# A change to a kernel

A Trainium2 kernel in raw Bass. Each change is traced through the code before it is run; then its result is given, and at the end why.

## The inputs

From the reference program:

~~~python
D_MODEL = 2048
BATCH = 1
SEQ = 256
DEPTH = 2
D_MIX = D_MODEL
HEAD_DIM = 128
N_HEADS_A = 8
N_HEADS_B = 8
D_A = N_HEADS_A * HEAD_DIM
D_B = N_HEADS_B * HEAD_DIM
IDX_HEADS = 16
IDX_DIM = 64
TOPK_MAX = 256
Q_BLOCK = 128
RET_CHUNK = 128
N_BUCKETS = 32
MAX_EXACT = 16
MAX_DISTANCE = 128
ROPE_BASE = 10000.0
EPS = 1e-6
IN_SIZES = (D_A, HEAD_DIM, HEAD_DIM, D_A, IDX_HEADS * IDX_DIM, IDX_DIM, IDX_HEADS, D_B, D_B, D_B, D_B)
N_IN = 2 * D_A + 2 * HEAD_DIM + IDX_HEADS * IDX_DIM + IDX_DIM + IDX_HEADS + 4 * D_B
DEPTH_2 = 1
PLE_DIM = 256
D_CONV = D_MODEL // 2
CONV_K = 3
D_REC = D_MODEL // 2
HG_HEAD_DIM = 128
HG_HEADS = D_REC // HG_HEAD_DIM
HG_VDIM = D_REC // HG_HEADS
CHUNK = 64
LB_FLOOR = 1e-30
IN_SPLITS = [D_CONV, D_CONV, D_CONV, D_CONV,
             D_REC, D_REC, D_REC, D_REC,
             D_MODEL, D_MODEL]
IN_COLS = sum(IN_SPLITS)
_drawn_inputs = setup_inputs
def setup_inputs(seed=0):
    out = dict(first_inputs(seed))
    for name, value in second_inputs(seed + 1).items():
        if name != "x":
            out[name + "_2"] = value
    return out
def setup_inputs(seed=0):
    import zlib
    import numpy as np
    out = dict(_drawn_inputs(seed))
    spreads = {}
    factors = {'q_norm_gain': 8.0,
     'k_norm_gain': 8.0,
     'ret_norm_gain': 4.968,
     'norm_mix_g_2': 4.236,
     'hg_norm_g_2': 64.0,
     'ple_norm_g_2': 64.0,
     'final_norm_g_2': 7.743,
     'p_2': 8.0,
     'w_ple_gate_2': 8.0,
     'w_ple_proj_2': 8.0}
    for name, (base, spread) in spreads.items():
        noise = np.random.default_rng([zlib.crc32(name.encode()), seed]).standard_normal(out[name].shape)
        drawn = base * np.exp(spread * noise) if base else spread * noise
        out[name] = __import__('jax').numpy.asarray(drawn.astype(out[name].dtype))
    for name, factor in factors.items():
        out[name] = (out[name] * factor).astype(out[name].dtype)
    return out
~~~

## The kernel

This version passes the check below. Parts that the changes do not touch are left out, as marked.

~~~python
from contextlib import ExitStack, contextmanager
import math
import numpy as np
import concourse.bass as bass
from concourse import mybir
F32 = mybir.dt.float32
F32R = mybir.dt.float32r
BF16 = mybir.dt.bfloat16
I32 = mybir.dt.int32
U8 = mybir.dt.uint8
ALU = mybir.AluOpType
ACT = mybir.ActivationFunctionType
AX = mybir.AxisListType.X
ds = bass.ds
P = 128
D = 2048
S = 256
M = S // P
KT = D // P
DEPTH = 2
HD = 128
NH = 8
# ... lines 23 to 31 left out
CH = 512
# ... lines 33 to 42 left out
GB = VB + DA
N_IN = GB + DA
NCH = N_IN // CH
TAIL = N_IN - NCH * CH
IN2 = 6 * D
# ... lines 48 to 53 left out
C_EPS = C_NB + 1
# ... lines 55 to 67 left out
KPG = P // NB
# ... lines 69 to 73 left out
FRONT = 3
# ... lines 75 to 77 left out
RAW = 4
FRONT_RAW = RAW + 3
EARLY_HOMES = (4, 3, 0, 1, 2)
HOMES = (5, 6, 1, 2, 4, 3, 0)
# ... lines 82 to 87 stand in the diff
    k = np.zeros((P, C_N), np.float32)
    k[:, C_ID:C_ID + P] = np.eye(P)
    r = np.arange(P)
    k[:, C_MASK:C_MASK + P] = (r[None, :] >= r[:, None])
# ... lines 92 to 113 left out
    def __init__(self, eng, sem, start=0):
        self.eng, self.sem, self.n, self.i, self.per, self.base = eng, sem, start, None, 0, 0
    def next(self, more=1):
        self.n += more
        return self.n + self.base if self.i is None else self.i * self.per + (self.base + self.n)
# ... lines 119 to 135 left out
def build(nc, x, c, positions, rel_bias, norm_gain, w_mod, b_mod, w_in, q_norm_gain, k_norm_gain, ret_norm_gain,
# ... lines 137 to 139 left out
    with ctx:
        def sb(name, shape, dt=F32):
            return ctx.enter_context(nc.sbuf_tensor(name, shape, dt))
        def sem(name):
            return ctx.enter_context(nc.semaphore(name))
        xres = sb("xres", [P, M, D])
        ht_hi = sb("ht_hi", [P, KT, S], F32R)
        ht_lo = sb("ht_lo", [P, KT, S], F32R)
        proj = sb("proj", [P, M, 8192])
        raw = sb("raw", [P, RAW, 4, CH])
        w_hi = sb("w_hi", [P, SPL, 2, CH], F32R)
        w_lo = sb("w_lo", [P, SPL, 2, CH], F32R)
# ... lines 152 to 162 left out
        st = sb("st", [P, 64])
# ... lines 164 to 168 left out
        eps = kst[:, C_EPS:C_EPS + 1]
# ... lines 170 to 197 left out
        def xt(k, n=1):
            return proj[:, k // 8, D + k % 8 * S:D + (k % 8 + n) * S]
# ... lines 200 to 241 left out
        def of_outputs(l):
            return lambda k: None if k < NH else v2("ret_norm_gain", l * NH + k - NH)
        def gains(name):
            return lambda k: v2(name, k)
# ... lines 246 to 251 stand in the diff
            return sps[:, j // 4 % 2, :]
        gates = nc.dram_tensor("gates", (DEPTH * KT, P), F32, kind="Internal").ap()
        embedded = nc.dram_tensor("embedded", (S, D), F32, kind="Internal").ap()
        p_in = proj[:, :, 2304:2560]
# ... lines 256 to 262 stand in the diff
        s_vec = sem("s_vec")
        s_pos = sem("s_pos")
        s_rb = sem("s_rb")
        vec_turned = sem("vec_turned")
        vec_ready = sem("vec_ready")
# ... lines 268 to 272 left out
        split_used = sem("split_used")
# ... lines 274 to 383 left out
        p_turned = sem("p_turned")
        p_hi = sem("p_hi")
        p_lo = sem("p_lo")
        x_half = sem("x_half")
# ... lines 388 to 397 stand in the diff
        emb_landed = sem("emb_landed")
        fin_g = sem("fin_g")
        s_out = sem("s_out")
        x_rows = x[0].rearrange("(m p) d -> p m d", p=P)
        out_rows = out[0].rearrange("(m p) d -> p m d", p=P)
# ... lines 403 to 468 left out
        def _(sp):
            free = Seen(sp, raw_read)
            def slot_read(t):
                modulation, count = first_slots[t]
                if modulation:
                    sp.wait_ge(mod_read, count)
                else:
                    sp.wait_ge(raw_read, count)
            def slot_free(t):
                if earlier(t) is not None:
                    slot_read(earlier(t))
                elif first_home(t) == RAW + 1:
                    sp.wait_ge(onehot_ready, 24)
                    sp.wait_ge(keys_spread, 24)
                elif first_home(t) == RAW + 2:
                    sp.wait_ge(onehot_used, 24)
# ... lines 485 to 491 left out
            def vector_rows(name, ap, done):
                o, k = V2[name]
                sp.dma_start(xn[o:o + k, 0, 0, :], ap.rearrange("l (k p) -> (l k) p", p=P)).then_inc(done, 16)
            sp.dma_start(kst[:, :], consts).then_inc(s_const, 16)
# ... lines 496 to 498 left out
            sp.dma_start(xres[:, :, :], x_rows).then_inc(s_x, 16)
            sp.dma_start(vcol[0:96, 0:P], b_mod.rearrange("l (k p) -> (l k) p", p=P)).then_inc(s_vec, 16)
            sp.dma_start(vcol[96:128, 0:P], norm_gain.rearrange("l (k p) -> (l k) p", p=P)).then_inc(s_vec, 16)
# ... lines 502 to 506 left out
            sp.dma_start(xn[o:o + k, 0, 0, :], conv_w_2[0].rearrange("t (k p) -> (t k) p", p=P)).then_inc(s_vec, 16)
            for j in range(2, RAW):
                mod_pair(0, j)
            def pieces(src, col, n, width=CH, kts=4):
                for j in range(RAW):
                    sp.wait_ge(raw_read, free.next(2))
                    sp.dma_start(raw[:, j, 0:kts, 0:width], src(j, col, width)).then_inc(raw_landed[j], 16)
            def land_pair(slot, src):
                sp.wait_ge(raw_read, free.next(2))
                sp.dma_start(raw[:, slot, :, :].rearrange("p (k a) n -> p k (a n)", a=2), src).then_inc(raw_landed[slot], 16)
            def land(slot, src, width=CH):
                sp.wait_ge(raw_read, free.next(2))
                sp.dma_start(raw[:, slot, :, 0:width], src).then_inc(raw_landed[slot], 16)
            def first_weights(i, g):
                t = w_t(i, g)
                slot_free(t)
                sp.dma_start(first_raw(t), full(wi[0])(i, CHUNKS[g] * CH, CH)).then_inc(raw_landed[first_home(t)], 16)
# ... lines 524 to 539 left out
            for l in range(DEPTH):
                for k, g in enumerate(CHUNKS + [NCH] + [0, 1, 2, 3]):
                    if l == 0 and k < FRONT:
                        continue
                    rows, mods = PLAN[l][k]
                    w, width = full(wi[l] if k <= NCH else wo[l]), TAIL if g == NCH else CH
                    for j in range(4):
                        if (l, k, j) == (0, FRONT, 0):
                            slot_read(4 * SLOTS - RAW)
                        land(rows[j], w(j, g * CH, width), width)
                        if 2 * j + 1 in mods:
                            n, q, slot = mods[2 * j + 1]
                            land_pair(slot, wm[n // 6][:, 2 * q:2 * q + 2, n % 6 * 2 * CH:(n % 6 + 1) * 2 * CH])
                if l == 0:
                    for j in range(RAW):
                        sp.wait_ge(raw_read, free.next(2))
                        sp.dma_start(raw[:, j, 0:2, :], wp2[:, :, j * CH:(j + 1) * CH]).then_inc(raw_landed[j], 16)
            sp.dma_start(lvm[:, :, :], levels).then_inc(s_levels, 16)
            for col, n in W2_PARTS:
                with loop(sp, n, {free: 8}) as i:
# ... lines 560 to 563 left out
            with loop(sp, 4, {free: 8}) as i:
                pieces(two, i * CH, CH)
            with loop(sp, 4, {free: 8}) as i:
                pieces(full(wo2), i * CH, CH)
# ... lines 568 to 576 stand in the diff
            pe.sem_inc(turned, 2)
            pe.sem_inc(mod_summed, 2)
            pe.sem_inc(qn_turned, 2)
            pe.sem_inc(hg_turned, 1)
# ... lines 581 to 599 left out
                    pe.wait_ge(turn_lo, t_lo.ahead(2))
            def gemm(turns, halves, group, width=CH, side=None, side_per=None, at=None,
                     ready=None, reads=1, by_rows=False):
                assert turns == 1 or not at
# ... lines 604 to 624 stand in the diff
                            if x == len(halves) - 4:
                                last_by_rows(x)
                            continue
                        buf = (x // group + base) % 2
                        if ready and first:
                            ready(x)
# ... lines 631 to 636 stand in the diff
                                start, stop = x % group == 0 and u == 0, x % group == group - 1 and u == len(kts) - 1
                                o = acc[:, buf, m, 0:width]
                                pe.matmul(o, hi_m, w_hi[:, slot, u, 0:width], start=start, stop=False)
                                pe.matmul(o, hi_m, w_lo[:, slot, u, 0:width], start=False, stop=False)
                                mm = pe.matmul(o, lo_m, w_hi[:, slot, u, 0:width], start=False, stop=stop)
                        mm.then_inc(split_used, 1)
# ... lines 643 to 657 left out
                per = {taken: len(halves) // group, lo: len(halves)}
# ... lines 659 to 667 left out
            def chunk_halves(n):
                return [(h % SPL, (2 * h, 2 * h + 1)) for h in range(8)] * n
# ... lines 670 to 711 left out
            def spread_keys(n):
# ... lines 713 to 716 left out
                for e in range(CH // w):
                    at = P * (g0 + e)
                    mm = pe.matmul(key_cols(n)[:, e * w:(e + 1) * w], key_pick[:, at:at + P], b_t, start=True, stop=True)
                mm.then_inc(keys_spread, 1)
            def look_up(n):
# ... lines 722 to 725 left out
                for e in range(CH // w):
                    for m in range(w // P):
                        c = (n % 4 * (CH // w) + e) * KPG * NH + m * S
                        for b in range(3):
                            mm = pe.matmul(bias_cols(n)[:, c:c + KPG * NH], onehot[:, n % 4, e * w + m * P:e * w + (m + 1) * P],
                                           rb_parts[:, b, :], start=b == 0, stop=b == 2)
                mm.then_inc(onehot_used, 1)
            def mod_slot(i, j):
# ... lines 734 to 737 left out
                for u in range(2):
                    c_col = v2("c", 2 * j + u).broadcast_to([P, 32])
                    for b in range(2):
                        g = 32 * (2 * b + u)
                        mm = pe.matmul(tps[g:g + 32, 1, :], c_col, first_raw(t)[:, 2 * u + b, :], start=j == 0, stop=j == 7)
                mm.then_inc(mod_read, 1)
# ... lines 744 to 746 left out
            def pair_sums():
                m_taken.skip(2)
                pe.wait_ge(mod_ready, m_ready.next())
                for j in range(4):
                    mm = pe.matmul(tps[:, 1, 2 * j:2 * j + 2], mrows[:, j * P:(j + 1) * P], picks, start=True, stop=True)
                mm.then_inc(mod_summed, 2)
# ... lines 753 to 761 left out
            def quarter_half(i, g, h, begin=0, end=4):
# ... lines 763 to 767 left out
                slot = (2 * FRONT * i + 2 * g + h) % SPL
                for u, m in [(u, m) for u in range(2) for m in range(M)][begin:end]:
                    kt = 4 * i + 2 * h + u
                    hi_m, lo_m = (t[:, kt, m * P:(m + 1) * P] for t in (ht_hi, ht_lo))
# ... lines 772 to 774 left out
                    mm = pe.matmul(o, lo_m, w_hi[:, slot, u, :], start=False, stop=kt == KT - 1)
                if end == 4:
                    mm.then_inc(split_used, 1)
            def last_quarter_half(h):
                slot = (2 * FRONT * 3 + h) % SPL
                tiles = [(u, m, 12 + 2 * h + u, slice(m * P, (m + 1) * P)) for u in range(2) for m in range(M)]
                pe.wait_ge(hi_ready, 2 * FRONT * 3 + h + 1)
                for u, m, kt, at in tiles:
                    if m == 0:
                        pe.wait_ge(turn_hi, kt + 1)
# ... lines 785 to 790 left out
                for u, m, kt, at in tiles:
                    mm = pe.matmul(acc[:, 0, m, :], ht_lo[:, kt, at], w_hi[:, slot, u, :], start=False, stop=kt == KT - 1)
                mm.then_inc(split_used, 1)
# ... lines 794 to 1016 left out
            def hgrn_scores(w):
# ... lines 1018 to 1033 left out
                for lv in range(3):
                    h = 64 >> lv
                    for m, c0 in enumerate(at):
                        for s0 in range(0, P, 2 * h):
                            for s in range(s0, s0 + h, 32):
                                n, t = min(h, 32), slice(s0 + h, s0 + 2 * h)
                                mm = pe.matmul(region[m][0][s:s + n, t], wk[:, lv, c0 + s:c0 + s + n],
                                               wk[:, lv, c0 + t.start:c0 + t.stop], start=True, stop=True)
                mm.then_inc(hg_a, 1)
# ... lines 1043 to 1092 left out
                            tr = pe.transpose(tps[:, b, m * P:(m + 1) * P], proj[:, m, col:col + P], ident)
                        tr.then_inc(turned, 1)
            def outputs_ready(x):
                if x < 4:
# ... lines 1097 to 1103 stand in the diff
                        conv_turn(b, u=False)
            for col, n in W2_PARTS:
                if col == GATES:
                    gemm(n // 2, chunk_halves(2), 8, side=hgrn,
                         side_per={s: 2 for s in (hin, hsig, hx1, hx2, hat_r, haxr, hyr)})
                elif col == REC:
                    gemm(n // 2, chunk_halves(2), 8, ready=early_ready, side=late_side(x_columns, x_added))
                else:
                    gemm(n // 2, chunk_halves(2), 8)
            for side in (hgrn_end, None, conv_first, conv_second):
                gemm(1, chunk_halves(2), 8, side=side)
            def mixed(p):
                pe.wait_ge(turn_in, t_in.next(2))
            def mixed_columns(k, m):
                return xn[:, k % 2, m, :]
# ... lines 1119 to 1125 stand in the diff
            gemm(1, chunk_halves(2), 8, side=early_side(8, x_columns, x_mixed))
            gemm(1, chunk_halves(2), 8, ready=early_ready, side=late_side(x_columns, x_mixed))
            gemm(1, chunk_halves(2), 8, by_rows=True)
        @block.scalar
        def _(act):
# ... lines 1131 to 1136 left out
            landed = [Seen(act, s, landed_start(4 * SLOTS - RAW + j)) for j, s in enumerate(raw_landed[:RAW])]
            slot_free = Seen(act, split_used)
            results = Seen(act, split_used, SPL)
            groups = [0]
            t_out = Seen(act, turned, 2)
            def link(ins):
                ins.then_inc(act_link, 1)
                act.wait_ge(act_link, linked.next())
            linked = Seen(act, act_link)
            def split(turns, nh, group, width=CH, halves=2, evac=None, side=None, side_per=None, at=None,
                      prior=None, flush=True, turning=None, scales=None):
                gb = nh // group
                base = groups[0] % 2
                groups[0] += turns * gb
                def take(g, b):
                    act.wait_ge(split_used, results.next(group))
                    evac(g, b)
                def body(t, first):
                    for x in range(nh):
                        j = x // halves % RAW
# ... lines 1157 to 1159 left out
                        if x % halves == 0:
                            act.wait_ge(raw_landed[j], landed[j].next(16))
                        act.wait_ge(split_used, slot_free.next())
                        act.activation(w_hi[:, x % SPL, :, 0:width],
                                       raw[:, j, 2 * (x % halves):2 * (x % halves) + 2, 0:width],
                                       ACT.Copy).then_inc(hi_ready, 1)
# ... lines 1166 to 1169 left out
                        if x % group == min(3, group - 1):
                            g = x // group - 1
                            if evac and not (first and x < group):
                                take(t * gb + g, (g + base) % 2)
                        if first and prior and x == 3:
                            last, n = prior
                            act.wait_ge(split_used, results.next(8))
                            last(n, 1 - base)
# ... lines 1178 to 1189 left out
            def turn_tile(k, scale):
                act.wait_ge(turned, t_out.next())
                act.activation(ht_hi[:, k, :], tps[:, k % 2, 0:S], ACT.Copy, scale=scale).then_inc(turn_hi, 1)
            def layer_pair(p, scales):
# ... lines 1194 to 1196 left out
                else:
# ... lines 1198 to 1200 left out
                    for e in range(2):
                        scale, bias = scales(2 * p + e)
                        r = act.activation(h32[:, p % 2, e, :], tps[:, p % 2, e * S:(e + 1) * S], ACT.Identity,
                                           scale=scale, bias=bias)
                    r.then_inc(formed_a, 1)
                    act.wait_ge(formed_a, p // 2 + 1)
                act.activation(ht_hi[:, 2 * p:2 * p + 2, :], h32[:, p % 2, :, :], ACT.Copy).then_inc(turn_hi, 2)
            def early_pair(p, gain=None):
                act.wait_ge(turned, t_out.next(2))
                for e in range(2):
                    k = 2 * p + e
                    act.activation(ht_hi[:, k, :], tps[:, p % 2, e * S:(e + 1) * S], ACT.Copy,
                                   **({"scale": gain(k)} if gain and gain(k) is not None else {})).then_inc(turn_hi, 1)
# ... lines 1214 to 1222 left out
            def row_square(m, g, at):
                act.activation(proj[:, m, at + g * CH:at + (g + 1) * CH], xres[:, m, g * CH:(g + 1) * CH], ACT.Square,
                               accum_out=st[:, 56 + 4 * m + g:57 + 4 * m + g]).then_inc(squares_ready, 1)
# ... lines 1226 to 1228 left out
            def row_root():
                act.wait_ge(row_summed, rsum.next())
                act.activation(st[:, 2:4], st[:, 0:2], ACT.Sqrt, bias=eps, scale=1.0 / D).then_inc(root_ready, 1)
# ... lines 1232 to 1257 left out
            def turned_rows(k):
                act.wait_ge(xt_turned, k // 2 + 1)
                act.activation(xt(k, 2), tps[:, 0, :], ACT.Copy).then_inc(xt_ready, 1)
            def scaled_rows(i):
                if i == 0:
                    act.wait_ge(rstd_ready, 1)
                for m in range(M):
                    act.activation(xs[:, m, i * CH:(i + 1) * CH], xres[:, m, i * CH:(i + 1) * CH], ACT.Copy,
                                   scale=st[:, 22 + m:23 + m]).then_inc(xs_ready, 1)
            def tiles_high(k):
                act.wait_ge(xt_ready, k // 2 + 1)
                act.wait_ge(columns_ready, k // 4 + 1)
                for e in range(2):
                    scale, bias_col = of_layer(0)(k + e)
# ... lines 1272 to 1279 left out
            act.activation(vcol[:, P + KT:P + NV2], tps[:, 0, P + KT:P + NV2], ACT.Copy).then_inc(vec_ready, 1)
            bias_out(3)
            turned_rows(0)
            def first_half(i, g, h):
# ... lines 1284 to 1286 left out
                act.wait_ge(split_used, slot_free.next())
                act.activation(w_hi[:, (2 * FRONT * i + 2 * g + h) % SPL, :, :], first_raw(t)[:, 2 * h:2 * h + 2, :],
                               ACT.Copy).then_inc(hi_ready, 1)
# ... lines 1290 to 1324 left out
            def embedding_out(t, x, first):
                if first and x in (0, 1):
                    for c in (2 * x, 2 * x + 1):
                        if c == 0:
                            act.wait_ge(rstd_ready, 4)
                        act.activation(xl[:, 0, c * CH:(c + 1) * CH], xres[:, 0, c * CH:(c + 1) * CH], ACT.Copy,
                                       scale=st[:, 22:23]).then_inc(rows_scaled[0], 1)
# ... lines 1332 to 1356 left out
            for l in range(DEPTH):
# ... lines 1358 to 1387 left out
                def squares(a, z):
                    act.wait_ge(acc_taken, first_acc + (6 if a else 7))
                    for m in range(M):
                        for h in range(a, z):
                            r = act.activation(sq[:, (h - a) * HD:(h - a + 1) * HD], proj[:, m, h * HD:(h + 1) * HD], ACT.Square,
                                               accum_out=st[:, 4 + 9 * m + h:5 + 9 * m + h])
# ... lines 1394 to 1413 left out
                def heads(t, x, first):
# ... lines 1415 to 1426 left out
                    if n == 7:
                        for b in range(2):
                            act.wait_ge(max_ready, mx.next())
                            act.activation(lg[:, b, 0:P], lg[:, b, 0:P], ACT.Exp, bias=st[:, 44 + 2 * b:45 + 2 * b],
                                           accum_out=st[:, 48 + 2 * b:49 + 2 * b])
                            act.activation(lg[:, b, P:384], lg[:, b, P:384], ACT.Exp, bias=st[:, 45 + 2 * b:46 + 2 * b],
                                           accum_out=st[:, 49 + 2 * b:50 + 2 * b]).then_inc(probs_ready, 1)
                def retention(u):
                    if u % 4 == 0 and 8 <= u <= 20:
                        for b in range(2):
# ... lines 1437 to 1439 left out
                            for m in range(M):
                                q = C_QG + m * NH + 2 * (u // 4 - 2) + b
                                r = act.activation(ro[:, b, m, :], sps[:, b, m * P:(m + 1) * P], ACT.Copy,
                                                   scale=kst[:, q:q + 1])
# ... lines 1444 to 1455 left out
                def up12(g, b):
                    cut = 0 if g else GB - 12 * CH
# ... lines 1458 to 1465 left out
                else:
                    act.wait_ge(split_used, SPL + 6 * FRONT + 2)
                    down6(0, 0)
                def front_end(t, x, first):
                    if x == 1:
                        act.wait_ge(split_used, SPL + 6 * FRONT + 4)
                        down6(1, 1)
                    index_keys(t, x + 8, first)
                def third(g, b):
                    act.activation(proj[:, :, 4 * CH:5 * CH], sps[:, :, :], ACT.Copy).then_inc(acc_taken, 1)
# ... lines 1476 to 1506 left out
                if l == 0:
# ... lines 1508 to 1515 left out
                    act.wait_ge(x_half, 1)
# ... lines 1517 to 1526 left out
            def hgrn_cross():
                act.wait_ge(hg_a, hga.next())
                act.activation(hax, tps[:, 0, 0:P], ACT.Copy).then_inc(hg_axr, 1)
            def hgrn_squares():
                act.wait_ge(hg_o, hgo.next())
                for m in range(M):
                    act.activation(hy[:, m, :], tps[:, 1, S + m * P:S + (m + 1) * P], ACT.Square,
                                   scale=HD ** -0.5, accum_out=st[:, m:m + 1]).then_inc(hg_ss, 1)
# ... lines 1535 to 1538 left out
            def hgrn(t, x, first):
# ... lines 1540 to 1547 left out
                if n == 5:
# ... lines 1549 to 1551 left out
                    act.activation(hqs[c], tps[:, 0, 0:S], ACT.Copy).then_inc(hg_sig, 1)
# ... lines 1553 to 1564 left out
            def first_columns(t, x, first):
                early_tiles(x, None, True, gains("norm_mix_g_2"))
                row_steps(x, lambda g: act.wait_ge(x_ready, xr.next()), 3 * DEPTH + 1)
# ... lines 1568 to 1580 left out
            def conv_in(b):
                act.wait_ge(cv_turned, cvt.next())
                act.activation(ut[:, b, 2:258], tps[:, b, 0:S], ACT.Copy).then_inc(cv_u, 1)
# ... lines 1584 to 1594 left out
            def outputs(t, x, first):
# ... lines 1596 to 1598 left out
                if first and x in (2, 3, 6, 7):
                    for k in range(2) if x == 2 else range(2, 4) if x == 3 else range(2 * x - 8, 2 * x - 6):
                        act.wait_ge(cv_y, 2 + (NH if k < 4 else NH - 4 + k + 1))
                        act.activation(ht_hi[:, NH + k, :], yp[:, k, :], ACT.Copy).then_inc(ya_hi, 1)
            def conv_evac(pair):
                def evac(g, b):
                    col = pair[g]
                    o = cg2[:, :, col:col + CH] if col < BG else proj[:, :, col - BG:col - BG + CH]
                    scaled_by_row(o, b, ACT.Silu if col >= ZA else ACT.Copy)
# ... lines 1608 to 1615 left out
            def last_inputs(t, x, first):
                early_tiles(x, None, True)
                if x == 10:
                    act.dma_start(emb_in, embedded.rearrange("(m p) d -> p m d", p=P)).then_inc(emb_landed, 16)
# ... lines 1620 to 1622 left out
            def end_square(m, g):
                act.activation(proj[:, m, g * CH:(g + 1) * CH], xres[:, m, g * CH:(g + 1) * CH], ACT.Square, scale=D ** -0.5,
                               accum_out=end_sums[:, m, g:g + 1]).then_inc(end_squares, 1)
            def gate_tiles(t, x, first):
                early_tiles(x, None, True, gains("ple_norm_g_2"))
                row_steps(x, lambda g: act.wait_ge(acc_taken, ngroups + 8 + g + 1), 3 * DEPTH + 2)
                if x == 15:
# ... lines 1630 to 1635 stand in the diff
                    act.wait_ge(x_ready, 2 + 8 + x // 8 + 2)
                    for m in range(M):
                        end_square(m, x // 8 + 1)
            gate_first, gate_last = (to_proj(func=ACT.Sigmoid, base=a, rows=True) for a in (0, 2 * CH))
            split(1, 16, 8, evac=gate_first, side=gate_tiles, flush=False)
# ... lines 1641 to 1659 stand in the diff
            dve.sem_inc(mod_taken, 1)
            dve.sem_inc(turn_lo, 2)
            dve.sem_inc(dots_used, 2)
            dve.sem_inc(y_ready, 2)
# ... lines 1664 to 1667 left out
            def link(ins):
                ins.then_inc(dve_link, 1)
                dve.wait_ge(dve_link, linked.next())
            hi = Seen(dve, hi_ready)
            results = Seen(dve, split_used, SPL)
            groups = [0]
            t_hi, t_lo = Seen(dve, turn_hi), Seen(dve, turn_lo)
            def split(turns, nh, group, width=CH, halves=2, evac=None, side=None, side_per=None, at=None,
                      turning=None, scales=None, prior=None, prior_at=3, flush=True):
                gb = nh // group
                base = groups[0] % 2
                groups[0] += turns * gb
                def take(g, b):
                    dve.wait_ge(split_used, results.next(group))
                    evac(g, b)
                def body(t, first):
                    for x in range(nh):
                        j = x // halves % RAW
# ... lines 1686 to 1693 left out
                        dve.tensor_tensor(w_lo[:, x % SPL, :, 0:width],
                                          raw[:, j, 2 * (x % halves):2 * (x % halves) + 2, 0:width],
                                          w_hi[:, x % SPL, :, 0:width].bitcast(F32), ALU.subtract)\
                           .then_inc(raw_read, 2 // halves)
                        own.skip(2 // halves)
# ... lines 1699 to 1702 left out
                        if x % halves == 0:
# ... lines 1704 to 1706 left out
                        if at and x % 8 in mods:
                            n, q, slot = mods[x % 8]
                            mod_piece(n, q, slot)
                        if evac and x % group == min(3, group - 1) and not (first and x < group):
                            g = x // group - 1
                            take(t * gb + g, (g + base) % 2)
                        if first and prior and x == prior_at:
                            last, n, size = prior
                            dve.wait_ge(split_used, results.next(size))
# ... lines 1716 to 1737 left out
            def layer_scaled(p, scales):
                if p % 2:
# ... lines 1740 to 1742 left out
                    for e in range(2):
                        scale, bias = scales(2 * p + e)
# ... lines 1745 to 1783 left out
            for j, edge in enumerate(EDGES[SIGNS:]):
                dve.wait_ge(clip_ready, j + 1)
                dve.scalar_tensor_tensor(bucket, rel, edge, bucket, ALU.is_ge, ALU.add).then_inc(clip_ready, 1)
            def buckets():
                dve.wait_ge(clip_ready, 1 + len(EDGES) - SIGNS)
                dve.wait_ge(sign_used, SIGNS)
                dve.scalar_tensor_tensor(bucket_b, sps[:, 1, 0:384], 0.5, bucket, ALU.mult, ALU.add).then_inc(buckets_ready, 1)
# ... lines 1791 to 1798 left out
            def mod_piece(n, q, slot):
# ... lines 1800 to 1802 left out
                dve.wait_ge(raw_landed[slot], m_land[slot].next(16))
# ... lines 1804 to 1828 left out
            def row_inverse():
                dve.wait_ge(root_ready, root.next())
                dve.reciprocal(st[:, 22:24], st[:, 2:4]).then_inc(rstd_ready, 1)
# ... lines 1832 to 1865 left out
            def columns(i):
                at = slice(4 * i, 4 * i + 4)
                dve.wait_ge(mod_summed, m_sum.next(2))
                dve.tensor_tensor(modc_pairs[:, :, at], tps[:, 1, 0:8].rearrange("p (k a) -> p a k", a=2), b_pairs[:, :, at],
                                  ALU.add).then_inc(mod_taken, 2)
                dve.wait_ge(mod_taken, 1 + 2 * (i + 1))
                dve.scalar_tensor_tensor(acol[:, at], modc[:, KT + 4 * i:KT + 4 * i + 4], 1.0,
                                         v1("norm_gain", 4 * i, 4), ALU.add, ALU.mult).then_inc(columns_ready, 1)
# ... lines 1874 to 2130 left out
            def first_columns(t, x, first):
                early_tiles(x, None, True, gains("norm_mix_g_2"))
                row_steps(x)
# ... lines 2134 to 2257 left out
            for n, side in enumerate((hgrn_end, None, conv_first, conv_second)):
# ... lines 2259 to 2262 left out
            def merge(g, b):
                e = g % 2
                gt = proj[:, :, ds(6144 - e * 2048 + (g - e) * (CH // 2), CH)]
                dve.tensor_tensor(gt, acc[:, b, :, :], gt, ALU.mult).then_inc(acc_taken, 1)
# ... lines 2267 to 2269 left out
            def add_x(g, b):
                xs = xres[:, :, ds(g * CH, CH)]
                dve.tensor_tensor(xs, acc[:, b, :, :], xs, ALU.add).then_inc(acc_taken, 1)
# ... lines 2273 to 2277 left out
            def weighted(g):
                dve.wait_ge(acc_taken, accs.next())
                e, xs = (a[:, :, g * CH:(g + 1) * CH] for a in (emb_in, xres))
                link(dve.tensor_tensor(e, e, proj[:, :, g * CH:(g + 1) * CH], ALU.mult))
                dve.tensor_tensor(xs, xs, e, ALU.add).then_inc(x_ready, 1)
# ... lines 2283 to 2288 left out
                if x == 5 or x == 13:
                    weighted(x // 8 + 1)
            dve.wait_ge(emb_landed, 16)
            split(1, 16, 8, prior=(add_x, 3, 8), side=gate_columns)
# ... lines 2293 to 2310 stand in the diff
            pool.wait_ge(s_const, 16)
            pool.tensor_copy(key_pick.rearrange("p (k b) -> p k b", b=NB), bc(ident, NB)).then_inc(pick_ready, 1)
            linked = Seen(pool, pool_link)
            def link(ins):
                ins.then_inc(pool_link, 1)
                pool.wait_ge(pool_link, linked.next())
# ... lines 2317 to 2341 left out
            for l in range(DEPTH):
# ... lines 2343 to 2354 left out
                rs9 = st[:, 4:22].rearrange("p (m h) -> p m h", m=M)
# ... lines 2356 to 2366 left out
                with loop(pool, 2, {qnf: 4, lbf: 4}) as i:
                    for n in range(4):
# ... lines 2369 to 2373 left out
                        pool.tensor_tensor(lb_s[:, b, :], bias[:, ds(h, 1), :].rearrange("p a k -> p (a k)"), mb,
                                           ALU.add).then_inc(lb_ready, 1)
# ... lines 2376 to 2390 left out
            def hgrn_scale():
                pool.wait_ge(hg_ss, hss.next(2))
                link(pool.tensor_tensor(st[:, 2:4], st[:, 0:2], eps.broadcast_to([P, M]), ALU.add))
                pool.tensor_tensor(st[:, 4:6], st[:, 2:4], kst[:, C_PW:C_PW + 2], ALU.pow).then_inc(hg_rstd, 1)
# ... lines 2395 to 2451 left out
            for m in range(M):
                pool.wait_ge(end_summed, m + 1)
                pool.tensor_tensor(st[:, 22 + m:23 + m], st[:, m:m + 1], kst[:, C_PW:C_PW + 1], ALU.pow).then_inc(rstd_ready, 1)
# ... lines 2455 to 2470 left out
~~~

## The check

Each version is built for the chip and then run in the instruction-level simulator with its race detector on. The run must end, and the outputs must be finite and agree with the reference within bounds. A version can fail by a data race, a semaphore race, a deadlock, NaN or inf, wrong values, a read of memory that it has not written, or a refusal by the build. The simulator fills memory that was never written with NaN and refuses most reads of bytes that still belong to an earlier tile.

## Change 1, to the kernel above

~~~diff
--- before.py
+++ after.py
@@ -82,6 +82,7 @@
 LATE = 13
 SPL = 4
 TURNS = {p + 1: p for p in range(8)}
+LAST = ((0, 0, 0, CH), (1, 1, 0, CH // 2), (2, 1, CH // 2, CH))
 MOD_AFTER = {1: 1, 7: 2, 10: 3, 13: 4, 16: 5, 19: 6, 22: 7}
 LAYER = NCH + 1 + 4 + 4
 def constants():
@@ -246,6 +247,8 @@
         acc = ctx.enter_context(nc.psum_tensor("acc", [P, 2, M, CH], F32))
         tps = ctx.enter_context(nc.psum_tensor("tps", [P, 2, CH], F32))
         sps = ctx.enter_context(nc.psum_tensor("sps", [P, 2, CH], F32))
+        def last_home(i, buf):
+            return (acc[:, buf, 0, :], acc[:, buf, 1, 0:CH // 2], sps[:, 0, 0:CH // 2])[i]
         def key_cols(j):
             return acc[:, j // 2 % 2, j % 2, :]
         def bias_cols(j):
@@ -256,7 +259,7 @@
         pt_hi, pt_lo = ht_hi[:, 4:6, :], ht_lo[:, 4:6, :]
         emb = proj[:, :, 4096:6144]
         xg = proj[:, :, 2048:2048 + 3 * CH]
-        end_sums = st[:, 44:54].rearrange("p (m g) -> p m g", m=M)
+        end_sums = st[:, 42:54].rearrange("p (m g) -> p m g", m=M)
         emb_in = proj[:, 1, 4096:8192].rearrange("p (m n) -> p m n", m=M)
         s_const = sem("s_const")
         s_x = sem("s_x")
@@ -388,10 +391,11 @@
         formed_a = sem("formed_a")
         formed_d = sem("formed_d")
         gate_ready = sem("gate_ready")
-        rows_done = [sem(f"rows_done{m}") for m in range(M)]
+        act_rows = [sem(f"act_rows{m}") for m in range(M)]
+        dve_rows = [sem(f"dve_rows{m}") for m in range(M)]
         x_scaled = sem("x_scaled")
         rows_scaled = [sem(f"rows_scaled{m}") for m in range(M)]
-        first_rows = sem("first_rows")
+        last_gates = sem("last_gates")
         end_squares = sem("end_squares")
         end_summed = sem("end_summed")
         emb_out = sem("emb_out")
@@ -568,9 +572,16 @@
             with loop(sp, 4, {free: 8}) as i:
                 pieces(full(wg2), i * CH, CH)
             for m in range(M):
-                sp.wait_ge(rows_done[m], 3)
-                sp.dma_start(out_rows[:, m, :], proj[:, m, 0:D]).then_inc(s_out, 16)
-            sp.wait_ge(s_out, 16 * M)
+                def columns(a):
+                    return a.rearrange("p (a b n) -> p a b n", a=2, b=2)
+                sp.wait_ge(dve_rows[m], 1)
+                sp.dma_start(out_rows[:, m, 2 * CH:3 * CH], proj[:, m, 2 * CH:3 * CH]).then_inc(s_out, 16)
+                sp.wait_ge(act_rows[m], 1)
+                sp.dma_start(out_rows[:, m, 0:CH], proj[:, m, 0:CH]).then_inc(s_out, 16)
+                sp.wait_ge(dve_rows[m], 2)
+                sp.wait_ge(act_rows[m], 2)
+                sp.dma_start(columns(out_rows[:, m, :])[:, :, 1, :], columns(proj[:, m, 0:D])[:, :, 1, :]).then_inc(s_out, 16)
+            sp.wait_ge(s_out, 16 * 3 * M)
         @block.tensor
         def _(pe):
             pe.sem_inc(split_used, SPL)
@@ -604,21 +615,27 @@
                 base = taken.n % 2
                 def last_by_rows(n):
                     buf = (n // group + base) % 2
-                    for m in range(M):
+                    for i, (_, m, cut, end) in enumerate(LAST):
                         for x, (slot, kts) in enumerate(halves[n:]):
                             if m == 0:
                                 pe.wait_ge(raw_read, lo.next(reads))
                             for u, kt in enumerate(kts):
                                 hi_m, lo_m = (a[:, kt, m * P:(m + 1) * P] for a in (ht_hi, ht_lo))
-                                o = acc[:, buf, m, 0:width]
-                                pe.matmul(o, hi_m, w_hi[:, slot, u, 0:width], start=False, stop=False)
-                                pe.matmul(o, hi_m, w_lo[:, slot, u, 0:width], start=False, stop=False)
-                                mm = pe.matmul(o, lo_m, w_hi[:, slot, u, 0:width], start=False,
+                                o = last_home(i, buf)
+                                pe.matmul(o, hi_m, w_hi[:, slot, u, cut:end], start=False, stop=False)
+                                pe.matmul(o, hi_m, w_lo[:, slot, u, cut:end], start=False, stop=False)
+                                mm = pe.matmul(o, lo_m, w_hi[:, slot, u, cut:end], start=False,
                                                stop=x == 3 and u == len(kts) - 1)
-                            if m == 1:
-                                mm.then_inc(split_used, 1)
-                        if m == 0:
-                            mm.then_inc(first_rows, 1)
+                        mm.then_inc(last_gates, 1)
+                def last_chunk(x, buf, slot, kts):
+                    for u, kt in enumerate(kts):
+                        for i, (_, m, cut, end) in enumerate(LAST):
+                            hi_m, lo_m = (a[:, kt, m * P:(m + 1) * P] for a in (ht_hi, ht_lo))
+                            o = last_home(i, buf)
+                            pe.matmul(o, hi_m, w_hi[:, slot, u, cut:end], start=x % group == 0 and u == 0, stop=False)
+                            pe.matmul(o, hi_m, w_lo[:, slot, u, cut:end], start=False, stop=False)
+                            mm = pe.matmul(o, lo_m, w_hi[:, slot, u, cut:end], start=False, stop=False)
+                    mm.then_inc(split_used, 1)
                 def body(t, first):
                     for x, (slot, kts) in enumerate(halves):
                         if by_rows and x >= len(halves) - 4:
@@ -631,6 +648,9 @@
                         if x % group == 0:
                             pe.wait_ge(acc_taken, taken.next())
                         pe.wait_ge(raw_read, lo.next(reads))
+                        if by_rows and x >= len(halves) - group:
+                            last_chunk(x, buf, slot, kts)
+                            continue
                         for u, kt in enumerate(kts):
                             for m in range(M):
                                 hi_m, lo_m = (a[:, kt, m * P:(m + 1) * P] for a in (ht_hi, ht_lo))
@@ -1097,7 +1117,7 @@
                     pe.wait_ge(turn_lo, t_lo.ahead(2) - 6 + 2 * x)
                 else:
                     pe.wait_ge(ya_lo, 2 * x - 6)
-            def last_gates(t, x, first):
+            def early_gates(t, x, first):
                 if first and (x == 1 or x == 3):
                     pe.wait_ge(turn_lo, t_lo.ahead(2))
                     for b in range(2):
@@ -1119,7 +1139,7 @@
             def x_mixed(p):
                 if p in (0, 4, 6):
                     pe.wait_ge(acc_taken, mixed_from + (2 if p == 0 else p // 2 + 1))
-            gemm(3, chunk_halves(1), 4, ready=outputs_ready, side=last_gates)
+            gemm(3, chunk_halves(1), 4, ready=outputs_ready, side=early_gates)
             gemm(1, chunk_halves(1), 4, side=early_side(0, mixed_columns, mixed))
             mixed_from = taken.n + 2
             gemm(1, chunk_halves(2), 8, ready=early_ready, side=late_side(mixed_columns, mixed))
@@ -1630,6 +1650,7 @@
                     act.wait_ge(x_ready, 2 + 8 + 1)
                     for m in range(M):
                         act.activation(end_sums[:, m, 4:5], eps, ACT.Copy).then_inc(end_squares, 1)
+                        act.activation(end_sums[:, m, 5:6], eps, ACT.Copy, scale=0.0).then_inc(end_squares, 1)
                         end_square(m, 0)
             def last_rows(t, x, first):
                 if x == 7 or x == 15:
@@ -1641,19 +1662,28 @@
             split(1, 16, 8, evac=gate_last, side=last_rows, prior=(gate_first, 1), flush=False)
             last = (groups[0] - 1) % 2
             at = slice(3 * CH, 4 * CH)
-            for m in range(M):
-                if m == 0:
-                    act.wait_ge(first_rows, 1)
-                else:
-                    act.wait_ge(split_used, results.next(8))
-                act.activation(proj[:, m, at], acc[:, last, m, :], ACT.Sigmoid, scale=st[:, 22 + m:23 + m])\
-                   .then_inc(gate_ready, 1)
-                act.wait_ge(x_half, 2 + m)
-                end_square(m, 3)
+            def last_gate(n, m, cut, end):
+                act.wait_ge(last_gates, n + 1)
+                act.activation(proj[:, m, 3 * CH + cut:3 * CH + end], last_home(n, last), ACT.Sigmoid,
+                               scale=st[:, 22 + m:23 + m]).then_inc(gate_ready, 1)
+            def last_square(n, m, cut, end):
+                act.wait_ge(x_half, 2 + n)
+                o = slice(3 * CH + cut, 3 * CH + end)
+                act.activation(proj[:, m, o], xres[:, m, o], ACT.Square, scale=D ** -0.5,
+                               accum_out=end_sums[:, m, 3 + 2 * (cut > 0):4 + 2 * (cut > 0)]).then_inc(end_squares, 1)
+            def first_columns(m):
                 act.wait_ge(x_scaled, 2)
                 act.wait_ge(rstd_ready, 3 * DEPTH + 3 + m)
-                act.activation(proj[:, m, 0:2 * CH], xg[:, m, 0:2 * CH], ACT.Copy, scale=st[:, 22 + m:23 + m])\
-                   .then_inc(rows_done[m], 1)
+                for g in range(2):
+                    act.activation(proj[:, m, g * CH:(g + 1) * CH], xg[:, m, g * CH:(g + 1) * CH], ACT.Copy,
+                                   scale=st[:, 22 + m:23 + m]).then_inc(act_rows[m], 1)
+            last_gate(*LAST[0])
+            last_square(*LAST[0])
+            first_columns(0)
+            for part in LAST[1:]:
+                last_gate(*part)
+                last_square(*part)
+            first_columns(1)
         @block.vector
         def _(dve):
             dve.sem_inc(raw_read, 8)
@@ -2293,18 +2323,25 @@
             split(1, 16, 8, side=last_rows)
             at = slice(3 * CH, 4 * CH)
             dve.wait_ge(fin_g, 16)
-            for m in range(M):
-                dve.wait_ge(gate_ready, m + 1)
-                link(dve.tensor_tensor(emb_in[:, m, at], emb_in[:, m, at], proj[:, m, at], ALU.mult))
-                dve.tensor_tensor(xres[:, m, at], xres[:, m, at], emb_in[:, m, at], ALU.add).then_inc(x_half, 1)
-                dve.wait_ge(end_squares, 9 + m)
+            def last_weighted(n, m, cut, end):
+                dve.wait_ge(gate_ready, n + 1)
+                o = slice(3 * CH + cut, 3 * CH + end)
+                link(dve.tensor_tensor(emb_in[:, m, o], emb_in[:, m, o], proj[:, m, o], ALU.mult))
+                dve.tensor_tensor(xres[:, m, o], xres[:, m, o], emb_in[:, m, o], ALU.add).then_inc(x_half, 1)
+            def last_columns(m):
+                dve.wait_ge(end_squares, 11 + 2 * m)
                 dve.tensor_reduce(st[:, m:m + 1], end_sums[:, m, :], AX, ALU.add).then_inc(end_summed, 1)
                 dve.wait_ge(x_scaled, 3)
                 dve.wait_ge(rstd_ready, 3 * DEPTH + 3 + m)
                 dve.tensor_scalar(proj[:, m, 2 * CH:3 * CH], xg[:, m, 2 * CH:3 * CH], st[:, 22 + m:23 + m], None, ALU.mult)\
-                   .then_inc(rows_done[m], 1)
+                   .then_inc(dve_rows[m], 1)
                 dve.scalar_tensor_tensor(proj[:, m, at], xres[:, m, at], st[:, 22 + m:23 + m], proj[:, 0, 4096 + 3 * CH:6144],
-                                         ALU.mult, ALU.mult).then_inc(rows_done[m], 1)
+                                         ALU.mult, ALU.mult).then_inc(dve_rows[m], 1)
+            last_weighted(*LAST[0])
+            last_columns(0)
+            for part in LAST[1:]:
+                last_weighted(*part)
+            last_columns(1)
         @block.gpsimd
         def _(pool):
             pool.sem_inc(x_ready, 2)
~~~

### Trace

1. Hunks in order.
   - `LAST` gives three parts of the final gate chunk: row block 0 with columns 0:512, row block 1 with 0:256, row block 1 with 256:512.
   - `last_home` maps them to `acc[:, buf, 0, :]`, `acc[:, buf, 1, 0:256]` and `sps[:, 0, 0:256]`.
   - `end_sums` grows from `st` columns 44:54 to 42:54, six per row block.
   - Semaphores: `rows_done` becomes `act_rows` and `dve_rows`; `first_rows` becomes `last_gates`.
   - SP: three output DMAs per row block, final wait 96.
   - PE: `last_by_rows` runs over three parts, `last_chunk` is new, and the function `last_gates` is renamed `early_gates`.
   - ACT: a zero is written to `end_sums[:, m, 5:6]`; the ending becomes `last_gate`, `last_square` and `first_columns`.
   - DVE: the ending becomes `last_weighted` and `last_columns`, with new `end_squares` thresholds.

2. Are the PSUM homes distinct banks? `acc` is [P,2,2,512] F32, which is four 2 KiB banks. `tps` and `sps` take two each, eight in total. For one `buf`, the three homes are two `acc` banks and bank 0 of `sps`. The Trainium skill's PSUM page states that a starting matmul clears the written bits of the whole bank on the quadrants it writes, so these three groups, open at once on all 128 partitions and each with its own start, need three banks, and they have them.

3. Are the accumulation groups whole? `chunk_halves(2)` has 16 halves and the group is 8.
   - x = 0..7 takes the ordinary path.
   - At x = 8 the code waits on `acc_taken` and `raw_read`, then `x >= len(halves) - group` gives 8 >= 8, so `last_chunk` runs for x = 8..11.
   - At x = 8, u = 0, `start=x % group == 0 and u == 0` is true on the first matmul of each part and false afterwards.
   - At x = 12, `last_by_rows(12)` has buf = (1 + base) % 2, the same as at x = 8. It adds halves 12..15 for part 0, then part 1, then part 2, all with `start=False`.
   - `stop` is set at x == 3, u == 1.
   
   Each part gets 8 halves of two k-tiles, which is all 16. `cut:end` slices w by the part's width, and the output width matches: 512, 256, 256.

4. Are the waits inside the reordered tail right? `if m == 0` holds only for part 0, so `lo.next` is taken four times, once per half 12..15. Their slots are 0..3, all distinct, and nothing refills them later. Parts 1 and 2 read the same slots after that. The count closes.

5. `last_by_rows` no longer increments `split_used`. Who could starve?
   - ACT's `slot_free` starts with `pe.sem_inc(split_used, SPL)`, so half 15 needs half 11 to be finished, and `last_chunk` still increments for 8..11.
   - `gate_last` is taken at x = 11 for halves 0..7.
   - That split has `flush=False`, so it leaves the last group alone.
   - The old closing `results.next(8)` is removed and replaced by `act.wait_ge(last_gates, n + 1)`.
   - DVE's final split has no `evac` and no `prior`.
   
   No printed wait needs the four lost increments.

6. What does the `continue` after `last_chunk` skip? It skips lines 643 to 657, which are left out. The call is `gemm(1, chunk_halves(2), 8, by_rows=True)`, with no side, `at` or `ready`, so a side call there has nothing to run. The printed lines give no sign of other work.

7. Is `sps` bank 0 free at x = 8? The `acc_taken` wait concerns `acc`, so it does not itself name `sps`. Of the printed users of `sps`, bias lookup, retention and `third` lie in the layer loop, and `buckets` runs before it. After that come the whole second block and its gates, whose printed turning uses `tps`. By this gemm PE has waited on `acc_taken` and `turn_lo` increments that ACT and DVE issue long after those reads. Some second-block lines are unseen; nothing printed touches `sps` during the final gemm.

8. Bank conflicts at the end: ACT reads part 0's bank after `last_gates` 1 while PE writes the bank of part 1 or `sps`. It reads part 1's after 2 while PE writes `sps`. It reads `sps` after 3, when PE is finished. The increment sits on the part's last matmul, and the TensorE page says matmuls complete in program order.

9. Is `end_squares` counted correctly? In `gate_tiles` each row block gives the eps copy, the zero copy and `end_square(m, 0)`: 6 in all. `last_rows` gives two at x = 7 and two at x = 15, making 10. `last_square` brings 11, 12, 13. DVE waits for 11 + 2m, that is 11 and 13. Block 0 is complete at 11, and block 1 needs both its parts. The thresholds match.

10. Are all six columns written, with the right sums? Block 0 has columns 0..2 from the squares, 3 from part 0, 4 eps, 5 zero (eps times 0.0). Block 1 has part 1 in column 3, and part 2 in `3 + 2 * (cut > 0)` = 5. Could the zero land after that accumulator? DVE passes `end_squares` 11 in `last_columns(0)` before it gives `x_half` 3 and 4, and part 2's square waits for `x_half` 4. The zero is therefore complete before the square is issued.

11. Do columns 42 and 43 of `st` collide? Printed uses are 0:6, 4:22, 22:24, 44:52 and 56:64. Left-out lines of the layer loop may use 42 or 43, but that loop is over. The final stage's printed statistics use 0:4, 22:24 and 56:64, clear of the new range.

12. Does the ending deadlock?
   - ACT does gate 0, then waits `x_half` 2; the base of 1 comes from the earlier `act.wait_ge(x_half, 1)`. DVE gives 2 after `gate_ready` 1.
   - ACT squares, giving 11. DVE reduces, and Pool writes `st[:, 22]` and raises `rstd_ready`. Both scale block 0.
   - ACT then does gate 1, waits `x_half` 3, gate 2, waits 4; DVE matches with `gate_ready` 2 and 3.
   - `end_squares` 13 releases the second reduction.
   
   Every wait points backwards, so the chain ends.

13. WAR on `st[:, 22 + m]`: gates 1 and 2 scale by column 23, and Pool rewrites column 23 only after `end_summed` 2, which follows `end_squares` 13. Column 22 is likewise rewritten only after gate 0. On `proj[:, 1, at]`, ACT's square of a part follows DVE's read through `x_half`, and DVE's final write follows 13. The two halves of row block 1 do not overlap. DVE's read of its own `xres` result is fenced by `end_squares`, which ACT raises after seeing `x_half`.

14. Outputs: chunk 2 is sent after `dve_rows` 1, chunk 0 after `act_rows` 1. `columns` views 2048 as (2,2,512), and index 1 selects chunks 1 and 3, sent after both semaphores reach 2. Chunk 1 is ACT's second increment and chunk 3 DVE's second. Six DMAs of 16 make 96, and only the full total is awaited. Each new semaphore has a single incrementing engine, which removes the mixed increments of `rows_done`.

15. Names: PE's local `last_gates` would have hidden the semaphore, but it is renamed at both its definition and its use. ACT's `first_columns(m)` rebinds an older `first_columns(t, x, first)`, after the splits that would use that one have been traced. `last` and `last_home` resolve. The extra `link` call only advances `linked`. Operands are legal: PE writes PSUM, ACT reads PSUM and writes SBUF F32.

16. Weighing: no fault was met. The riskiest new access is PE's write of `sps[:, 0, 0:256]`, closed by the `pe.wait_ge(acc_taken, taken.next())` chain, which comes long after the last printed `sps` reader; next is the shared column 5, closed by `act.wait_ge(x_half, 2 + n)`. The forecast is a pass, with the remaining doubt on unseen users of `sps` and of `st` columns 42 and 43.

Verdict before the run: it passes the check (chance of passing: 86 in 100).

### Result

The version passed the check. It also gave the right result on a Trainium2 chip.

## Why change 1 passed

A near version failed with a data race:

~~~text
PsumBankConflict: PSUM bank conflict (core 0): Activation READ(acc) and the earlier PE WRITE(acc) both use PSUM bank 3, partitions 0-31, and nothing orders them: the earlier instruction is PE instruction #8945 and engine Activation is only synchronized with PE instructions through #8921.
Prior Instruction I-10418 :  PE Matmult out=[dt.float32@acc_set+1792:[[2048, 128], [1, 256]]] in=[dt.float32r@w_hi_set+3840:[[4096, 128], [1, 256]], dt.float32r@ht_lo_set+3968:[[4096, 128], [1, 128]]] start_tensor_calc=False stop_tensor_calc=True tile_size=(128, 128) tile_position=(0, 0)  update:S[last_gates]++1
[cut]
~~~

From that version to this one:

~~~diff
--- before.py
+++ after.py
@@ -248,4 +248,6 @@
         tps = ctx.enter_context(nc.psum_tensor("tps", [P, 2, CH], F32))
         sps = ctx.enter_context(nc.psum_tensor("sps", [P, 2, CH], F32))
+        def last_home(i, buf):
+            return (acc[:, buf, 0, :], acc[:, buf, 1, 0:CH // 2], sps[:, 0, 0:CH // 2])[i]
         def key_cols(j):
             return acc[:, j // 2 % 2, j % 2, :]
@@ -614,5 +616,5 @@
                 def last_by_rows(n):
                     buf = (n // group + base) % 2
-                    for m, cut, end in ((0, 0, width), (1, 0, width // 2), (1, width // 2, width)):
+                    for i, (_, m, cut, end) in enumerate(LAST):
                         for x, (slot, kts) in enumerate(halves[n:]):
                             if m == 0:
@@ -620,10 +622,19 @@
                             for u, kt in enumerate(kts):
                                 hi_m, lo_m = (a[:, kt, m * P:(m + 1) * P] for a in (ht_hi, ht_lo))
-                                o = acc[:, buf, m, cut:end]
+                                o = last_home(i, buf)
                                 pe.matmul(o, hi_m, w_hi[:, slot, u, cut:end], start=False, stop=False)
                                 pe.matmul(o, hi_m, w_lo[:, slot, u, cut:end], start=False, stop=False)
                                 mm = pe.matmul(o, lo_m, w_hi[:, slot, u, cut:end], start=False,
-                                               stop=end == width and x == 3 and u == len(kts) - 1)
+                                               stop=x == 3 and u == len(kts) - 1)
                         mm.then_inc(last_gates, 1)
+                def last_chunk(x, buf, slot, kts):
+                    for u, kt in enumerate(kts):
+                        for i, (_, m, cut, end) in enumerate(LAST):
+                            hi_m, lo_m = (a[:, kt, m * P:(m + 1) * P] for a in (ht_hi, ht_lo))
+                            o = last_home(i, buf)
+                            pe.matmul(o, hi_m, w_hi[:, slot, u, cut:end], start=x % group == 0 and u == 0, stop=False)
+                            pe.matmul(o, hi_m, w_lo[:, slot, u, cut:end], start=False, stop=False)
+                            mm = pe.matmul(o, lo_m, w_hi[:, slot, u, cut:end], start=False, stop=False)
+                    mm.then_inc(split_used, 1)
                 def body(t, first):
                     for x, (slot, kts) in enumerate(halves):
@@ -638,4 +649,7 @@
                             pe.wait_ge(acc_taken, taken.next())
                         pe.wait_ge(raw_read, lo.next(reads))
+                        if by_rows and x >= len(halves) - group:
+                            last_chunk(x, buf, slot, kts)
+                            continue
                         for u, kt in enumerate(kts):
                             for m in range(M):
@@ -1651,5 +1665,5 @@
             def last_gate(n, m, cut, end):
                 act.wait_ge(last_gates, n + 1)
-                act.activation(proj[:, m, 3 * CH + cut:3 * CH + end], acc[:, last, m, cut:end], ACT.Sigmoid,
+                act.activation(proj[:, m, 3 * CH + cut:3 * CH + end], last_home(n, last), ACT.Sigmoid,
                                scale=st[:, 22 + m:23 + m]).then_inc(gate_ready, 1)
             def last_square(n, m, cut, end):
~~~

The easiest place to break is the overlap in the tail. ACT evacuates row block 1, columns 0:256, after `last_gates` 2, while PE is still accumulating columns 256:512. `last_home` keeps them apart: part 1 is in `acc[:, buf, 1, 0:CH // 2]` and part 2 in `sps[:, 0, 0:CH // 2]`. Each is a different 2 KiB bank. `last_chunk` starts part 2 in its own bank at x = 8, and `last_gate` reads `last_home(n, last)`.

The near version used `acc[:, buf, m, cut:end]` for both halves of the row. Its message names the prior PE write: `acc_set+1792`, 256 wide. 1792 = 3 × 512 + 256, so this is bank 3, columns 256:512, with `update:S[last_gates]++1`. ACT was ordered only through #8921; 8945 − 8921 = 24 = 4 halves × 2 k-tiles × 3 matmuls, exactly one part. The ACT instruction is cut off; likely it is the part 1 gate read after `last_gates` 2.

The rule is in the message and in the skill's PSUM page: two engines must be ordered per bank and quadrant, even at disjoint columns.

The trace in hindsight. The forecast was right. Step 8 decided it: "It reads part 1's after 2 while PE writes `sps`", with the bank count of step 2 beneath it. One detail of step 7 is off: it puts the bias lookup in the layer loop, but SP's `slot_free`, which `first_weights` calls for the chunks that SP's layer loop skips, already waits for `onehot_used` 24, so those lookups come before that loop. That is earlier still, so the step's conclusion stands. 

Recounted: 10 `end_squares` before the tail, then 11, 12 and 13; output total 6 × 16 = 96.

Step 7 rests on left-out lines for who else uses `sps`, and its "long after those reads" is an inference; step 6 rests on the skipped remainder of the gemm body, and step 11 on unseen users of `st` columns 42 and 43. The simulator pass settles these three for the checker, and the chip run gave right values. Step 16 ranked the older `sps` readers as riskiest; the near run shows the ACT read beside PE's last part was the sharper spot.

To carry over. When an accumulated PSUM chunk is split into column parts so that one engine can read an early part while TensorE finishes a later one, check that the parts lie in different banks (or quadrants), since disjoint columns of one bank still conflict. Check too that each moved part gets its own starting matmul.
